# A change to a kernel

A Trainium2 kernel in Tile. Each change is traced through the code before it is run; then its result is given, and at the end why.

## The inputs

From the reference program:

~~~python
D_MODEL = 1024
BATCH = 1
SEQ = 1024
DEPTH = 1
HEAD_DIM = 64
ATTN_WIDTH = D_MODEL // 2
N_ATTN_HEADS = ATTN_WIDTH // HEAD_DIM
N_KV_HEADS = 2
GQA_GROUP = N_ATTN_HEADS // N_KV_HEADS
KV_WIDTH = N_KV_HEADS * HEAD_DIM
N_BRANCH = 3
MLP_WIDTH = D_MODEL - ATTN_WIDTH
MLP_GROUP_DIM = 64
N_MLP_GROUPS = MLP_WIDTH // MLP_GROUP_DIM
MIX_WIDTH = ATTN_WIDTH + MLP_WIDTH
IN_SIZES = (ATTN_WIDTH, KV_WIDTH, KV_WIDTH, KV_WIDTH, KV_WIDTH, KV_WIDTH, KV_WIDTH,
            N_BRANCH * N_ATTN_HEADS, MLP_WIDTH, MLP_WIDTH)
IN_WIDTH = sum(IN_SIZES)
CMP_LEN = 32
CMP_STRIDE = 16
CMP_HIDDEN = 256
SLC_LEN = 64
SLC_TOPK = 16
WINDOW = 512
QBLK = 64
CHUNK = 128
D_FF = -(-8 * D_MODEL // (3 * 256)) * 256
ALPHA = (2.0 * DEPTH) ** 0.25
BETA = (8.0 * DEPTH) ** -0.25
LN_EPS = 1e-5
NEG = -1e30
FORCED_SCORE = 1e6
kernel_name = "hymba_nsa_gmlp_deepnorm_adaln"
_first_inputs = setup_inputs
_narrow_inputs = setup_inputs
~~~

The reference program's inputs, by name, type and shape:

~~~text
x: float32 [1, 1024, 1024]
c: float32 [1, 1024]
w_ada: float32 [1, 1024, 6144]
b_ada: float32 [1, 6144]
w_in: float32 [1, 1024, 2328]
cmp_pos: float32 [1, 2, 32, 64]
cmp_w1: float32 [1, 2, 2048, 256]
cmp_w2: float32 [1, 2, 256, 64]
vn_g: float32 [1, 512]
vn_b: float32 [1, 512]
w_s: float32 [1, 8, 128, 128]
b_s: float32 [1, 8, 128]
out_g: float32 [1, 1024]
w_o: float32 [1, 1024, 1024]
ln1_g: float32 [1, 1024]
ln1_b: float32 [1, 1024]
w1: float32 [1, 1024, 2816]
w3: float32 [1, 1024, 2816]
w2: float32 [1, 2816, 1024]
ln2_g: float32 [1, 1024]
ln2_b: float32 [1, 1024]
~~~

## The kernel

This version passes the check below.

~~~python
from contextlib import ExitStack
import concourse.bass as bass
import concourse.tile as tile
from concourse import mybir
from concourse.masks import make_identity
from concourse._compat import with_exitstack
F32 = mybir.dt.float32
F32R = mybir.dt.float32r
AF = mybir.ActivationFunctionType
ALU = mybir.AluOpType
AX = mybir.AxisListType.X
PSUM = bass.MemoryType.PSUM
S = 1024
D = 1024
NT = 8
NK = 8
NH = 8
FF = 2816
NF = FF // 128
ALPHA = 2.0 ** 0.25
EPS = 1e-5
BIG = 4.0e32
SLOPE = [2.0 ** -(h + 1) for h in range(NH)]
OFF = {"q": 0, "kc": 512, "vc": 640, "ksl": 768, "vsl": 896, "kwn": 1024, "vwn": 1152, "gt": 1280, "u": 1304, "v": 1816}
def f(ap):
    return ap.bitcast(F32)
@with_exitstack
def hymba_kernel(ctx, tc, x, c, w_ada, b_ada, w_in, cmp_pos, cmp_w1, cmp_w2, vn_g, vn_b, w_s, b_s,
                 out_g, w_o, ln1_g, ln1_b, w1, w3, w2, ln2_g, ln2_b, out, dbg=None):
    nc = tc.nc
    x, out = x[0], out[0]
    w_ada, w_in, w_o, w1, w3, w2 = w_ada[0], w_in[0], w_o[0], w1[0], w3[0], w2[0]
    dma = nc.sync.dma_start
    def dump(name, ap):
        if dbg is not None and name in dbg:
            dma(dbg[name], ap)
    cst = ctx.enter_context(tc.tile_pool(name="cst", bufs=1))
    blk = ctx.enter_context(tc.tile_pool(name="blk", bufs=1))
    sml = ctx.enter_context(tc.tile_pool(name="sml", bufs=2))
    pss = ctx.enter_context(tc.tile_pool(name="pss", bufs=2, space=PSUM))
    psg = ctx.enter_context(tc.tile_pool(name="psg", bufs=4, space=PSUM))
    NB = 39
    NR = 5
    marks = []
    def mark(ins):
        marks.append(ins.ins)
    def load(o, i, la=4):
        d = dma(o, i)
        if len(marks) >= la:
            tc.add_manual_dep(d.ins, marks[-la].name,
                              mybir.DependencyInfo(mybir.DependencyClass.NoSync, mybir.DependencyReason.DATA), reason="pace")
        return d
    def RAW(nm="raw"):
        cnt[0] += 1
        return blk.tile([128, 1024], F32, tag="raw", name=f"{nm}{cnt[0]}", bufs=NR)
    cnt = [0]
    def B(shape=(128, 1024), dt=F32, nm="b"):
        cnt[0] += 1
        return blk.tile(list(shape), dt, tag="b", name=f"{nm}{cnt[0]}", bufs=NB)
    def H2(dt=F32, tag="h2", bufs=4):
        tag, bufs = ("pt", 4) if tag[:2] == "pt" else ("h2", 4)
        cnt[0] += 1
        return sml.tile([128, 512], dt, tag=tag, name=f"{tag}{cnt[0]}", bufs=bufs)
    def G(nm="g"):
        cnt[0] += 1
        return psg.tile([128, 512], F32, tag="g", name=f"{nm}{cnt[0]}", bufs=3)
    def mm3(o, lh, rh, start, stop, mk=True):
        nc.tensor.matmul(o, lh[0], rh[0], start=start, stop=False)
        nc.tensor.matmul(o, lh[0], rh[1], start=False, stop=False)
        r = nc.tensor.matmul(o, lh[1], rh[0], start=False, stop=stop)
        if stop and mk:
            mark(r)
    def rnd(e, o, i):
        if e == "A":
            nc.scalar.activation(o, i, AF.Copy)
        elif e == "P":
            nc.gpsimd.tensor_scalar(o, i, 1.0, 0.0, ALU.mult, ALU.add)
        else:
            nc.vector.tensor_copy(o, i)
    def sub(e, o, i, h):
        (nc.gpsimd if e == "P" else nc.vector).tensor_tensor(o, i, f(h), ALU.subtract)
    ident = cst.tile([128, 128], F32, name="ident")
    make_identity(nc, ident)
    ones = cst.tile([128, 128], F32, name="ones")
    nc.vector.memset(ones, 1.0)
    mhalf = cst.tile([128, 1], F32, name="mhalf")
    nc.vector.memset(mhalf, -0.5)
    def rstd(o, v, n, scale):
        nc.vector.tensor_scalar(o, v, scale, EPS, ALU.mult, ALU.add)
        nc.gpsimd.tensor_tensor(o, o, mhalf.to_broadcast([128, n]), ALU.pow)
    rows = cst.tile([88, 128], F32, name="rows")
    dma(rows[0:8], c.rearrange("o (k p) -> (o k) p", p=128))
    dma(rows[8:56], b_ada.rearrange("o (k p) -> (o k) p", p=128))
    dma(rows[56:64], ln1_g.rearrange("o (k p) -> (o k) p", p=128))
    dma(rows[64:72], ln1_b.rearrange("o (k p) -> (o k) p", p=128))
    dma(rows[72:80], out_g.rearrange("o (k p) -> (o k) p", p=128))
    dma(rows[80:88], b_s[0])
    wada = []
    def load_ada(j0, hf, k):
        t = RAW("ada")
        load(t.rearrange("p (a n) -> p a n", a=2),
            w_ada[k * 128:(k + 1) * 128, j0 * 1024:(j0 + 2) * 1024].rearrange("p (a n) -> p a n", a=2)[:, :, hf * 512:(hf + 1) * 512])
        return t
    xt = []
    for t in range(4):
        xb = B(nm="x")
        dma(xb, x[t * 128:(t + 1) * 128])
        xt.append(xb)
    ada0 = [load_ada(0, 0, k) for k in range(NK)]
    pc = G("pc")
    nc.tensor.transpose(out=pc[:, 0:88], in_=rows, identity=ident[0:88, 0:88])
    cols = cst.tile([128, 88], F32, name="cols")
    nc.vector.tensor_copy(cols, pc[:, 0:88])
    bcol, l1g, l1b, og, bs = cols[:, 8:56], cols[:, 56:64], cols[:, 64:72], cols[:, 72:80], cols[:, 80:88]
    cact = cst.tile([128, 8], F32, name="cact")
    nc.scalar.activation(cact, cols[:, 0:8], AF.Tanh, scale=0.5)
    nc.vector.scalar_tensor_tensor(cact, cact, 1.0, cols[:, 0:8], ALU.add, ALU.mult)
    nc.vector.tensor_scalar(cact, cact, 0.5, None, ALU.mult)
    def ada_acc(tiles, acc):
        for k in range(NK):
            if k == 0:
                nc.vector.tensor_scalar(acc, tiles[k], cact[:, 0:1], None, ALU.mult)
            else:
                nc.vector.scalar_tensor_tensor(acc, tiles[k], cact[:, k:k + 1], acc, ALU.mult, ALU.add)
    mod = cst.tile([128, 4, 8], F32, name="mod")
    def ada_cols(acc, hf, m, j0):
        p = G("pm")
        for a in range(2):
            for kk in range(4):
                o = a * 4 + kk
                nc.tensor.matmul(p[:, o:o + 1], acc[:, a * 512 + kk * 128:a * 512 + (kk + 1) * 128], ones[:, 0:1],
                                 start=True, stop=True)
        for a in range(2):
            j = j0 + a
            nc.vector.scalar_tensor_tensor(mod[:, m + a, hf * 4:hf * 4 + 4], p[:, a * 4:a * 4 + 4], float(a),
                                           bcol[:, j * 8 + hf * 4:j * 8 + hf * 4 + 4], ALU.add, ALU.add)
    acc0 = B(nm="acc")
    ada_acc(ada0, acc0)
    ada_cols(acc0, 0, 0, 0)
    ada1 = [load_ada(0, 1, k) for k in range(NK)]
    acc1 = B(nm="acc")
    ada_acc(ada1, acc1)
    ada_cols(acc1, 1, 0, 0)
    for t in range(4, 8):
        xb = B(nm="x")
        dma(xb, x[t * 128:(t + 1) * 128])
        xt.append(xb)
    hH = [B(dt=F32R, nm="hH") for _ in range(NK)]
    hL = [B(dt=F32R, nm="hL") for _ in range(NK)]
    for hf in range(2):
        cs = slice(hf * 512, hf * 512 + 512)
        for k in range(NK):
            p = G("pt")
            for j in range(4):
                nc.tensor.transpose(out=p[:, j * 128:(j + 1) * 128], in_=xt[hf * 4 + j][:, k * 128:(k + 1) * 128],
                                    identity=ident)
            t = H2(tag="hf")
            nc.scalar.activation(t, p, AF.Identity, scale=mod[:, 1, k:k + 1], bias=mod[:, 0, k:k + 1])
            rnd("P", hH[k][:, cs], t)
            sub("V", hL[k][:, cs], t, hH[k][:, cs])
    def split_w_ws(src, j0, eh="P", el="V"):
        raw = RAW()
        load(raw.rearrange("p (k n) -> p k n", k=NK), src[:, j0:j0 + 128].rearrange("(k p) n -> p k n", p=128))
        h, l = B(dt=F32R, nm="wH"), B(dt=F32R, nm="wL")
        rnd(eh, h, raw)
        sub(el, l, raw, h)
        return h, l
    def split_w_ts(src, j0, n, per, eh="P", el="V"):
        res = []
        for k0 in range(0, NK, per):
            m = min(per, NK - k0)
            raw = RAW()
            for (s0, s1, d0) in j0:
                load(raw[:, :per * n].rearrange("p (k n) -> p k n", n=n)[:, :m, d0:d0 + s1 - s0],
                    src[k0 * 128:(k0 + m) * 128, s0:s1].rearrange("(k p) n -> p k n", p=128))
            h, l = B(dt=F32R, nm="wH"), B(dt=F32R, nm="wL")
            rnd(eh, h[:, :m * n], raw[:, :m * n])
            sub(el, l[:, :m * n], raw[:, :m * n], h[:, :m * n])
            for i in range(m):
                res.append((h[:, i * n:(i + 1) * n], l[:, i * n:(i + 1) * n]))
        return res
    def proj_ts(t, w, n, o):
        sl = slice(t * 128, (t + 1) * 128)
        for k in range(NK):
            mm3(o, (hH[k][:, sl], hL[k][:, sl]), w[k], k == 0, k == NK - 1)
    def proj_ws(w, hf, o):
        cs = slice(hf * 512, hf * 512 + 512)
        for k in range(NK):
            ws = slice(k * 128, (k + 1) * 128)
            mm3(o, (w[0][:, ws], w[1][:, ws]), (hH[k][:, cs], hL[k][:, cs]), k == 0, k == NK - 1)
    vngb = B(nm="vngb")
    vng, vnb = vngb[:, 0:512], vngb[:, 512:1024]
    dma(vng, vn_g[0:1].to_broadcast([128, 512]))
    dma(vnb, vn_b[0:1].to_broadcast([128, 512]))
    def g64(ap):
        return ap.rearrange("p (g d) -> p g d", d=64)
    def bc64(ap, n):
        return ap.unsqueeze(2).to_broadcast([128, n, 64])
    ws_raw = B(nm="ws")
    dma(ws_raw.rearrange("p (g s) -> p g s", g=8), w_s[0].rearrange("g t s -> t g s"))
    nc.gpsimd.affine_select(out=ws_raw.rearrange("p (g s) -> p g s", g=8), in_=ws_raw.rearrange("p (g s) -> p g s", g=8),
                            pattern=[[0, 8], [-1, 128]], compare_op=ALU.is_ge, fill=0.0, base=0, channel_multiplier=1)
    wsH, wsL = B(dt=F32R, nm="wsH"), B(dt=F32R, nm="wsL")
    for a in range(2):
        p = G("pws")
        for g in range(4):
            nc.tensor.transpose(out=p[:, g * 128:(g + 1) * 128], in_=ws_raw[:, (a * 4 + g) * 128:(a * 4 + g + 1) * 128],
                                identity=ident)
        sl = slice(a * 512, a * 512 + 512)
        rnd("A", wsH[:, sl], p)
        sub("V", wsL[:, sl], p, wsH[:, sl])
    wv = split_w_ts(w_in, [(OFF["v"], OFF["v"] + 512, 0)], 512, 2)
    vnH = [[None] * 2 for _ in range(2)]
    vnL = [[None] * 2 for _ in range(2)]
    for t in range(NT):
        a, b = t // 4, t % 4
        if b % 2 == 0:
            vnH[a][b // 2], vnL[a][b // 2] = B(dt=F32R, nm="vnH"), B(dt=F32R, nm="vnL")
        o = G("pv")
        proj_ts(t, wv, 512, o)
        gv = H2(tag="gv", bufs=2)
        nc.scalar.activation(gv, o, AF.Gelu_apprx_tanh)
        st = sml.tile([128, 16], F32, name="st")
        nc.vector.tensor_reduce(out=st[:, 0:8], in_=g64(gv), op=ALU.add, axis=AX)
        nc.vector.tensor_scalar(st[:, 0:8], st[:, 0:8], 1.0 / 64, None, ALU.mult)
        nc.gpsimd.tensor_tensor(g64(gv), g64(gv), bc64(st[:, 0:8], 8), ALU.subtract)
        sq = H2(tag="sq", bufs=2)
        nc.scalar.activation(sq, gv, AF.Square)
        nc.vector.tensor_reduce(out=st[:, 8:16], in_=g64(sq), op=ALU.add, axis=AX)
        rstd(st[:, 8:16], st[:, 8:16], 8, 1.0 / 64)
        nc.vector.tensor_tensor(g64(gv), g64(gv), bc64(st[:, 8:16], 8), ALU.mult)
        nc.gpsimd.tensor_tensor(gv, gv, vng, ALU.mult)
        nc.gpsimd.tensor_tensor(gv, gv, vnb, ALU.add)
        sl = slice((b % 2) * 512, (b % 2) * 512 + 512)
        rnd("A", vnH[a][b // 2][:, sl], gv)
        sub("V", vnL[a][b // 2][:, sl], gv, vnH[a][b // 2][:, sl])
    wu = split_w_ts(w_in, [(OFF["u"], OFF["u"] + 512, 0)], 512, 2)
    ym = []
    for t in range(NT):
        if t % 2 == 0:
            yb = B(nm="ym")
            ym += [yb[:, 0:512], yb[:, 512:1024]]
            ym_blocks = yb
        o = G("pu")
        proj_ts(t, wu, 512, o)
        nc.scalar.activation(ym[t], o, AF.Gelu_apprx_tanh)
        if t % 2 == 0:
            continue
        a, b2 = t // 4, (t % 4) // 2
        vh, vl = vnH[a][b2], vnL[a][b2]
        for g in range(0, 8, 4):
            o = pss.tile([128, 1024], F32, tag="s", name=f"psv{t}_{g}")
            for gg in range(4):
                oo = o[:, gg * 256:gg * 256 + 128]
                ws = slice((g + gg) * 128, (g + gg + 1) * 128)
                pick = lambda v: v.rearrange("p (n g d) -> p n g d", n=2, d=64)[:, :, g + gg, :]
                mm3(oo, (wsH[:, ws], wsL[:, ws]), (pick(vh), pick(vl)), True, True, False)
            for gg in range(4):
                yv = ym_blocks.rearrange("p (n g d) -> p n g d", n=2, d=64)[:, :, g + gg, :]
                nc.vector.scalar_tensor_tensor(yv, o[:, gg * 256:gg * 256 + 128].rearrange("p (n d) -> p n d", d=64),
                                               bs[:, g + gg:g + gg + 1], yv, ALU.add, ALU.mult)
    def rms(y, n, st, e):
        sq = H2(tag="sq", bufs=2)
        nc.scalar.activation(sq[:, :n * 64], y, AF.Square)
        nc.vector.tensor_reduce(out=st[:, 0:n], in_=g64(sq[:, :n * 64]), op=ALU.add, axis=AX)
        rstd(st[:, 0:n], st[:, 0:n], n, 1.0 / 64)
        e.tensor_tensor(g64(y), g64(y), bc64(st[:, 0:n], n), ALU.mult)
    for t in range(NT):
        st = sml.tile([128, 16], F32, name="st")
        rms(ym[t], 8, st, nc.gpsimd)
    for t in range(NT):
        dump(f"ym{t}", ym[t])
    def ada_sec(j0):
        accs = []
        for hf in range(2):
            acc = B(nm="acc")
            ada_acc([load_ada(j0, hf, k) for k in range(NK)], acc)
            accs.append(acc)
        return accs
    def load_ada1(j, k):
        t = RAW("ada")
        load(t, w_ada[k * 128:(k + 1) * 128, j * 1024:(j + 1) * 1024])
        return t
    def ada_row(j, o):
        acc = B(nm="acc")
        ada_acc([load_ada1(j, k) for k in range(NK)], acc)
        br = RAW("br")
        load(br[0:1], b_ada[0:1, j * 1024:(j + 1) * 1024])
        nc.vector.tensor_tensor(acc[0:1], acc[0:1], br[0:1], ALU.add)
        for hf in range(2):
            p = G("pr")
            nc.tensor.matmul(p, ones, acc[:, hf * 512:hf * 512 + 512], start=True, stop=True)
            nc.vector.tensor_scalar(o[:, hf * 512:hf * 512 + 512], p, 1.0, None, ALU.add)
    g1r = B(nm="g1r")
    ada_row(2, g1r)
    a34 = ada_sec(3)
    for hf in range(2):
        ada_cols(a34[hf], hf, 2, 3)
    g2r = B(nm="g2r")
    ada_row(5, g2r)
    dump("mod", mod.rearrange("p a b -> p (a b)"))
    dump("g1r", g1r)
    A2 = cst.tile([128, 8], F32, name="A2")
    B2 = cst.tile([128, 8], F32, name="B2")
    nc.vector.tensor_tensor(A2, l1g, mod[:, 3, :], ALU.mult)
    nc.vector.tensor_tensor(B2, l1b, mod[:, 3, :], ALU.mult)
    nc.vector.tensor_tensor(B2, B2, mod[:, 2, :], ALU.add)
    posr = cst.tile([64, 64], F32, name="posr")
    dma(posr, cmp_pos[0].rearrange("a l d -> (a l) d"))
    posd = cst.tile([64, 2, 64], F32, name="posd")
    nc.vector.tensor_copy(posd[:, 0], posr)
    nc.vector.tensor_copy(posd[:, 1], posr)
    p = G("pp")
    nc.tensor.transpose(out=p[:, 0:64], in_=posd.rearrange("p a d -> p (a d)"), identity=ident[0:64, 0:64])
    posT = cst.tile([128, 64], F32, name="posT")
    nc.vector.tensor_copy(posT, p[:, 0:64])
    kcH = cst.tile([128, 2, 64], F32R, name="kcH")
    kcL = cst.tile([128, 2, 64], F32R, name="kcL")
    vcm = [cst.tile([128, 128], F32R, name=f"vcm{i}") for i in range(2)]
    for a in range(2):
        wk = split_w_ws(w_in, OFF["kc" if a == 0 else "vc"])
        kT = B(nm="kT")
        for hf in range(2):
            o = G("pk")
            proj_ws(wk, hf, o)
            rnd("A", kT[:, hf * 512:hf * 512 + 512], o)
        bb = [B(nm="blk") for _ in range(2)]
        for q in range(2):
            bv = bb[q].rearrange("p (l v n) -> p l v n", l=8, v=2)
            nc.vector.memset(bv[:, :, :, 63:64], 0.0)
            for lp in range(2):
                for kv in range(2):
                    src = kT[kv * 64:kv * 64 + 64, :]
                    base = src[:, q * 16 + lp:q * 16 + lp + 1]
                    iv = bass.AP(tensor=base.tensor, offset=base.offset, ap=[list(base.ap[0]), [2, 8], [16, 63]])
                    pv = posT[kv * 64:kv * 64 + 64, a * 32 + q * 16 + lp:a * 32 + q * 16 + lp + 15:2]
                    eng = nc.vector if kv else nc.gpsimd
                    eng.tensor_tensor(bv[lp * 64:lp * 64 + 64, :, kv, 0:63], iv, pv.unsqueeze(2).to_broadcast([64, 8, 63]), ALU.add)
        hid = G("hid")
        for q in range(2):
            bH, bL = B(dt=F32R, nm="bH"), B(dt=F32R, nm="bL")
            rnd("A", bH, bb[q])
            sub("V", bL, bb[q], bH)
            for l4 in range(0, 8, 4):
                raw = RAW()
                r0 = (q * 8 + l4) * 128
                load(raw.rearrange("p (l n) -> p l n", l=4), cmp_w1[0, a, r0:r0 + 512].rearrange("(l p) n -> p l n", p=128))
                cH, cL = B(dt=F32R, nm="cH"), B(dt=F32R, nm="cL")
                rnd("P", cH, raw)
                sub("V", cL, raw, cH)
                for l in range(4):
                    s1 = slice((l4 + l) * 128, (l4 + l + 1) * 128)
                    s2 = slice(l * 256, (l + 1) * 256)
                    mm3(hid[:, 0:256], (bH[:, s1], bL[:, s1]), (cH[:, s2], cL[:, s2]),
                        q == 0 and l4 + l == 0, q == 1 and l4 + l == 7)
        hs = sml.tile([128, 256], F32, name="hs", bufs=1)
        nc.scalar.activation(hs, hid[:, 0:256], AF.Gelu_apprx_tanh)
        p = G("ph")
        for i in range(2):
            nc.tensor.transpose(out=p[:, i * 128:(i + 1) * 128], in_=hs[:, i * 128:(i + 1) * 128], identity=ident)
        hT = sml.tile([128, 2, 128], F32, name="hT", bufs=1)
        nc.vector.tensor_copy(hT.rearrange("p a n -> p (a n)"), p[:, 0:256])
        w2a = sml.tile([128, 2, 64], F32, name="w2a")
        dma(w2a, cmp_w2[0, a].rearrange("(i p) d -> p i d", p=128))
        p = G("pk2")
        if a == 0:
            w2d = sml.tile([128, 2, 2, 64], F32, name="w2d")
            for i in range(2):
                nc.vector.tensor_copy(w2d[:, :, i, :], w2a)
            for i in range(2):
                nc.tensor.matmul(p[:, 0:128], w2d[:, i].rearrange("p a d -> p (a d)"), hT[:, i, :], start=(i == 0), stop=(i == 1))
            kf = kcH.rearrange("p v n -> p (v n)")
            rnd("A", kf, p[:, 0:128])
            sub("V", kcL.rearrange("p v n -> p (v n)"), p[:, 0:128], kf)
        else:
            for i in range(2):
                nc.tensor.matmul(p[:, 0:64], hT[:, i, :], w2a[:, i, :], start=(i == 0), stop=(i == 1))
            for kv in range(2):
                src = p[kv * 64:kv * 64 + 64, 0:64]
                for z in range(2):
                    d = vcm[kv][z * 64:z * 64 + 64]
                    rnd("A", d[:, 0:64], src)
                v0 = vcm[kv][kv * 64:kv * 64 + 64]
                for z in range(2):
                    sub("V", vcm[kv][z * 64:z * 64 + 64, 64:128], src, v0[:, 0:64])
    dump("kcH", f(kcH.rearrange("p v n -> p (v n)")))
    dump("vc0", f(vcm[0]))
    dump("vc1", f(vcm[1]))
    KH, KL = {}, {}
    for br, nm in ((0, "ksl"), (1, "kwn")):
        wk = split_w_ws(w_in, OFF[nm])
        KL[br] = B(dt=F32R, nm="KL")
        for kv in range(2):
            KH[br, kv] = B(dt=F32R, nm="KH")
        for hf in range(2):
            cs = slice(hf * 512, hf * 512 + 512)
            o = G("pk")
            proj_ws(wk, hf, o)
            for kv in range(2):
                ps = slice(kv * 64, kv * 64 + 64)
                po = slice(64 - kv * 64, 128 - kv * 64)
                rnd("A", KH[br, kv][ps, cs], o[ps])
                sub("V", KL[br][ps, cs], o[ps], KH[br, kv][ps, cs])
                rnd("A" if kv else "V", KH[br, kv][po, cs], o[ps])
    vg = [(OFF["vsl"], OFF["vsl"] + 128, 0), (OFF["vwn"], OFF["vwn"] + 152, 128)]
    wvg = split_w_ts(w_in, vg, 280, 3)
    V = []
    gate = cst.tile([128, 8, 24], F32, name="gate")
    for t in range(NT):
        if t % 2 == 0:
            vb = B(dt=F32R, nm="V")
            V += [vb[:, 0:512], vb[:, 512:1024]]
        o = G("pvg")
        proj_ts(t, wvg, 280, o[:, 0:280])
        vv = V[t].rearrange("p (b z d) -> p b z d", b=4, z=2)
        ov = o[:, 0:256].rearrange("p (b d) -> p b d", d=64)
        rnd("A", vv[:, :, 0, :], ov)
        sub("V", vv[:, :, 1, :], ov, vv[:, :, 0, :])
        nc.scalar.activation(gate[:, t, :], o[:, 256:280], AF.Tanh, scale=0.5)
    gv2 = gate.rearrange("p t g -> p (t g)")
    nc.vector.tensor_scalar(gv2, gv2, 0.5, 0.5, ALU.mult, ALU.add)
    g0 = gate[:, 0, :].rearrange("p (h b) -> p h b", b=3)[:, :, 0]
    nc.gpsimd.affine_select(out=g0, in_=g0, pattern=[[0, 8]], compare_op=ALU.is_ge, fill=0.0, base=-31, channel_multiplier=1)
    dump("gate", gv2)
    Q = [None] * NH
    for pr in range(4):
        raw = RAW()
        rv = raw.rearrange("p (k a n) -> p k a n", k=NK, a=2)
        for a in range(2):
            j0 = (pr + 4 * a) * 64
            load(rv[:, :, a, :], w_in[:, j0:j0 + 64].rearrange("(k p) n -> p k n", p=128))
        wq = (B(dt=F32R, nm="wH"), B(dt=F32R, nm="wL"))
        rnd("P", wq[0], raw)
        sub("V", wq[1], raw, wq[0])
        for a in range(2):
            Q[pr + 4 * a] = B(dt=F32R, nm="Q")
        for hf in range(2):
            cs = slice(hf * 512, hf * 512 + 512)
            o = G("pq")
            proj_ws(wq, hf, o)
            for a in range(2):
                h = pr + 4 * a
                sc = 0.125 / SLOPE[h]
                ps = slice(a * 64, a * 64 + 64)
                po = slice(64 - a * 64, 128 - a * 64)
                nc.scalar.activation(Q[h][ps, cs], o[ps], AF.Copy, scale=sc)
                nc.vector.scalar_tensor_tensor(Q[h][po, cs], o[ps], sc, f(Q[h][ps, cs]), ALU.mult, ALU.subtract)
    dump("Q0", f(Q[0]))
    dump("Q5", f(Q[5]))
    distm = B(nm="distm")
    dwc = B(nm="dwc")
    nc.gpsimd.iota(distm, pattern=[[1, 1024]], base=-896, channel_multiplier=-1, allow_small_or_imprecise_dtypes=True)
    distw = dwc[:, 0:640]
    nc.gpsimd.affine_select(out=distm, in_=distm, pattern=[[-1, 1024]], compare_op=ALU.is_ge, fill=-BIG, base=896,
                            channel_multiplier=1)
    nc.gpsimd.affine_select(out=distw, in_=distm[:, 384:1024], pattern=[[1, 640]], compare_op=ALU.is_ge, fill=-BIG,
                            base=511 - 512, channel_multiplier=-1)
    distc = dwc[:, 640:760]
    nc.gpsimd.iota(distc, pattern=[[16, 120]], base=31 - 896, channel_multiplier=-1, allow_small_or_imprecise_dtypes=True)
    nc.gpsimd.affine_select(out=distc, in_=distc, pattern=[[-16, 120]], compare_op=ALU.is_ge, fill=-BIG, base=896 - 31,
                            channel_multiplier=1)
    dump("distm", distm)
    dump("distw", distw)
    dump("distc", distc)
    def softmax(P, ps, master, slope, nm, den):
        nc.vector.tensor_tensor_reduce(out=P, in0=ps, in1=master, scale=-slope, scalar=3.0e38, op0=ALU.add, op1=ALU.min,
                                       accum_out=nm)
        nc.scalar.activation(P, P, AF.Exp, scale=-1.0, bias=nm, accum_out=den)
    Y = []
    for i in range(NT):
        if i % 2 == 0:
            yb = B(nm="y")
            Y += [yb[:, 0:512], yb[:, 512:1024]]
        qs = slice(i * 128, (i + 1) * 128)
        for kv in range(2):
            hs4 = range(kv * 4, kv * 4 + 4)
            ot = psg.tile([128, 512], F32, tag="ot", name=f"ot{i}_{kv}", bufs=1)
            gv3 = gate[:, i, :].rearrange("p (h b) -> p h b", b=3)[:, kv * 4:kv * 4 + 4, :]
            kq = slice(kv * 64, kv * 64 + 64)
            for br in (0, 2, 1):
                st = sml.tile([128, 3, 4], F32, name="ast", bufs=4)
                if br == 0:
                    W, J0, J1 = 64, 0, 0
                elif br == 1:
                    W, J0, J1 = (i + 1) * 128, 0, i + 1
                else:
                    W, J0, J1 = min(i + 1, 5) * 128, max(0, i - 4), i + 1
                Ps = []
                if br == 0:
                    Pc = sml.tile([128, 4, 64], F32, name="Pc", bufs=2)
                    ps = pss.tile([128, 1024], F32, tag="s", name=f"pc{i}_{kv}")
                for hh, h in enumerate(hs4):
                    if br == 0:
                        o = ps[:, hh * 256:hh * 256 + 256]
                        bcv = lambda a: a[:, kv:kv + 1, :].to_broadcast([128, 4, 64])
                        nc.tensor.matmul(o, Q[h][:, qs], bcv(kcH), start=True, stop=False)
                        nc.tensor.matmul(o, Q[h][:, qs], bcv(kcL), start=False, stop=True)
                        P = Pc[:, hh, :]
                        softmax(P, o[:, 0:64], distc[:, 56 - 8 * i:120 - 8 * i], SLOPE[h], st[:, 0, hh:hh + 1], st[:, 1, hh:hh + 1])
                    else:
                        ps = pss.tile([128, 1024], F32, tag="s", name=f"ps{i}_{h}_{br}")
                        p0 = 128 if W == 640 else 0
                        for n0, n1 in ((p0, min(512, max(W, 256))), (512, p0 + W)):
                            if n1 <= n0:
                                continue
                            ks = slice(J0 * 128 + n0 - p0, J0 * 128 + n1 - p0)
                            nc.tensor.matmul(ps[:, n0:n1], Q[h][:, qs], KH[br - 1, kv][:, ks], start=True, stop=False)
                            nc.tensor.matmul(ps[:, n0:n1], Q[h][kq, qs], KL[br - 1][kq, ks], start=False, stop=True)
                        P = B(nm="P")[:, 0:W]
                        m = distm[:, 1024 - W:1024] if br == 1 else distw[:, 640 - W:640]
                        softmax(P, ps[:, p0:p0 + W], m, SLOPE[h], st[:, 0, hh:hh + 1], st[:, 1, hh:hh + 1])
                    Ps.append(P)
                nc.vector.reciprocal(st[:, 2, :], st[:, 1, :])
                nc.vector.tensor_tensor(st[:, 2, :], st[:, 2, :], gv3[:, :, br], ALU.mult)
                if br == 0:
                    nc.gpsimd.tensor_tensor(Pc, Pc, st[:, 2, :].unsqueeze(2).to_broadcast([128, 4, 64]), ALU.mult)
                    pt = G("ptc")
                    for hh in range(4):
                        nc.tensor.transpose(out=pt[0:64, hh * 128:(hh + 1) * 128], in_=Pc[:, hh, :], identity=ident)
                    pc2 = H2(dt=F32R, tag="ptH", bufs=2)
                    rnd("A", pc2[0:64], pt[0:64])
                    sub("V", pc2[64:128], pt[0:64], pc2[0:64])
                    nc.tensor.matmul(ot, vcm[kv], pc2, start=True, stop=False)
                else:
                    for hh in range(4):
                        nc.gpsimd.tensor_scalar(Ps[hh], Ps[hh], st[:, 2, hh:hh + 1], None, ALU.mult)
                    for j in range(J0, J1):
                        pt = G("ptp")
                        for hh in range(4):
                            nc.tensor.transpose(out=pt[:, hh * 128:(hh + 1) * 128], in_=Ps[hh][:, (j - J0) * 128:(j - J0 + 1) * 128],
                                                identity=ident)
                        ph, pl = H2(dt=F32R, tag="ptH", bufs=2), H2(dt=F32R, tag="ptL", bufs=2)
                        rnd("A", ph, pt)
                        sub("V", pl, pt, ph)
                        vs = V[j][:, ((br - 1) * 2 + kv) * 128:((br - 1) * 2 + kv + 1) * 128]
                        last = br == 1 and j == J1 - 1
                        nc.tensor.matmul(ot, vs, ph, start=False, stop=False)
                        lastpv = nc.tensor.matmul(ot, vs, pl, start=False, stop=last)
            mark(lastpv)
            os_ = H2(tag="os", bufs=2)
            nc.scalar.activation(os_, ot, AF.Copy)
            po = G("po")
            for hh in range(4):
                nc.tensor.transpose(out=po[:, hh * 128:(hh + 1) * 128], in_=os_[:, hh * 128:(hh + 1) * 128], identity=ident)
            nc.vector.tensor_reduce(out=Y[i][:, kv * 256:kv * 256 + 256].rearrange("p (h d) -> p h d", d=64),
                                    in_=po.rearrange("p (h z d) -> p h d z", z=2, d=64), op=ALU.add, axis=AX)
        dump(f"ya{i}", Y[i])
        st = sml.tile([128, 16], F32, name="st")
        rms(Y[i], 8, st, nc.gpsimd)
    wo = []
    for k in range(NK):
        raw = RAW("wor")
        load(raw, w_o[k * 128:(k + 1) * 128])
        nc.vector.scalar_tensor_tensor(raw, raw, og[:, k:k + 1], g1r, ALU.mult, ALU.mult)
        h, l = B(dt=F32R, nm="woH"), B(dt=F32R, nm="woL")
        rnd("P", h, raw)
        sub("V", l, raw, h)
        wo.append((h, l))
    lag = B(nm="lag")
    load(lag, ln1_g[0:1].to_broadcast([128, 1024]))
    nc.gpsimd.tensor_scalar(lag, lag, ALPHA, None, ALU.mult)
    lab = B(nm="lab")
    load(lab, ln1_b[0:1].to_broadcast([128, 1024]))
    nc.gpsimd.tensor_scalar(lab, lab, ALPHA, None, ALU.mult)
    def ln(r, z):
        st6 = sml.tile([128, 2, 6], F32, name="st6")
        mv = sml.tile([128, 4], F32, name="mv")
        for a in range(2):
            nc.vector.bn_stats(st6[:, a, :], r[:, a * 512:a * 512 + 512])
        nc.vector.bn_aggr(mv[:, 0:2], st6)
        rstd(mv[:, 2:3], mv[:, 1:2], 1, 1.0)
        nc.vector.scalar_tensor_tensor(mv[:, 3:4], mv[:, 0:1], -1.0, mv[:, 2:3], ALU.mult, ALU.mult)
        nc.scalar.activation(z, r, AF.Identity, scale=mv[:, 2:3], bias=mv[:, 3:4])
    R, Z = [], []
    h2H, h2L = {}, {}
    for t in range(NT):
        yH, yL = B(dt=F32R, nm="yH"), B(dt=F32R, nm="yL")
        for a in range(2):
            p = G("py")
            for j in range(4):
                nc.tensor.transpose(out=p[:, j * 128:(j + 1) * 128], in_=(ym[t] if a else Y[t])[:, j * 128:(j + 1) * 128],
                                    identity=ident)
            sl = slice(a * 512, a * 512 + 512)
            rnd("A", yH[:, sl], p)
            sub("V", yL[:, sl], p, yH[:, sl])
        xr = B(nm="xr")
        load(xr, x[t * 128:(t + 1) * 128])
        for hf in range(2):
            o = G("pwo")
            cs = slice(hf * 512, hf * 512 + 512)
            for k in range(NK):
                ks = slice(k * 128, k * 128 + 128)
                mm3(o, (yH[:, ks], yL[:, ks]), (wo[k][0][:, cs], wo[k][1][:, cs]), k == 0, k == NK - 1)
            nc.vector.scalar_tensor_tensor(xr[:, cs], xr[:, cs], ALPHA, o, ALU.mult, ALU.add)
        z = B(nm="z")
        ln(xr, z)
        Z.append(z)
        r = B(nm="R")
        nc.gpsimd.tensor_tensor(r, z, lag, ALU.mult)
        nc.gpsimd.tensor_tensor(r, r, lab, ALU.add)
        R.append(r)
        dump(f"R{t}", r)
        if t % 4 == 3:
            hf = t // 4
            for k in range(NK):
                if k % 2 == 0:
                    b1, b2 = B(dt=F32R, nm="h2H"), B(dt=F32R, nm="h2L")
                cs = slice((k % 2) * 512, (k % 2) * 512 + 512)
                h2H[hf, k], h2L[hf, k] = b1[:, cs], b2[:, cs]
                p = G("pz")
                for j in range(4):
                    nc.tensor.transpose(out=p[:, j * 128:(j + 1) * 128], in_=Z[hf * 4 + j][:, k * 128:(k + 1) * 128],
                                        identity=ident)
                tt = H2(tag="hf")
                nc.scalar.activation(tt, p, AF.Identity, scale=A2[:, k:k + 1], bias=B2[:, k:k + 1])
                rnd("P", h2H[hf, k], tt)
                sub("V", h2L[hf, k], tt, h2H[hf, k])
    def load_up(src, g):
        ra = []
        for a in range(2):
            raw = RAW()
            ra.append(raw)
            load(raw.rearrange("p (k n) -> p k n", k=4),
                src[a * 512:(a + 1) * 512, g * 256:(g + 1) * 256].rearrange("(k p) n -> p k n", p=128))
        return ra
    def split_up(ra, ff, el):
        h, l = B(dt=F32R, nm="wH"), B(dt=F32R, nm="wL")
        for a in range(2):
            iv = ra[a].rearrange("p (k n) -> p k n", k=4)[:, :, ff * 128:(ff + 1) * 128]
            hv = h[:, a * 512:a * 512 + 512].rearrange("p (k n) -> p k n", k=4)
            lv = l[:, a * 512:a * 512 + 512].rearrange("p (k n) -> p k n", k=4)
            rnd("A", hv, iv)
            sub(el, lv, iv, hv)
        return h, l
    l2g = l2b = None
    NG = NF // 2
    for g in range(NG):
        r1, r3 = load_up(w1, g), load_up(w3, g)
        acts = []
        for ff in range(2):
            s1 = split_up(r1, ff, "P")
            s3 = split_up(r3, ff, "P")
            aH, aL = B(dt=F32R, nm="aH"), B(dt=F32R, nm="aL")
            acts.append((aH, aL))
            for hf in range(2):
                cs = slice(hf * 512, hf * 512 + 512)
                o = []
                for w in (s1, s3):
                    p = G("pf")
                    for k in range(NK):
                        ws = slice(k * 128, k * 128 + 128)
                        mm3(p, (w[0][:, ws], w[1][:, ws]), (h2H[hf, k], h2L[hf, k]), k == 0, k == NK - 1)
                    o.append(p)
                s = H2(tag="hf")
                nc.scalar.activation(s, o[0], AF.Silu)
                nc.vector.tensor_tensor(s, s, o[1], ALU.mult)
                rnd("P", aH[:, cs], s)
                sub("V", aL[:, cs], s, aH[:, cs])
        w2s = []
        for ff in range(2):
            raw = RAW("w2r")
            r0 = (g * 2 + ff) * 128
            load(raw, w2[r0:r0 + 128])
            nc.vector.tensor_tensor(raw, raw, g2r, ALU.mult)
            h, l = B(dt=F32R, nm="w2H"), B(dt=F32R, nm="w2L")
            rnd("P", h, raw)
            sub("V", l, raw, h)
            w2s.append((h, l))
        if g == NG - 1:
            l2g = B(nm="l2g")
            load(l2g, ln2_g[0:1].to_broadcast([128, 1024]))
            l2b = B(nm="l2b")
            load(l2b, ln2_b[0:1].to_broadcast([128, 1024]))
        for t in range(NT):
            ts_ = slice(t * 128, t * 128 + 128)
            for hf in range(2):
                cs = slice(hf * 512, hf * 512 + 512)
                o = pss.tile([128, 1024], F32, tag="s", name=f"pd{g}_{t}_{hf}")[:, 0:512]
                for ff in range(2):
                    aH, aL = acts[ff]
                    mm3(o, (aH[:, ts_], aL[:, ts_]), (w2s[ff][0][:, cs], w2s[ff][1][:, cs]), ff == 0, ff == 1)
                nc.vector.tensor_tensor(R[t][:, cs], R[t][:, cs], o, ALU.add)
            if g == NG - 1:
                z = B(nm="zo")
                ln(R[t], z)
                nc.vector.tensor_tensor(z, z, l2g, ALU.mult)
                nc.gpsimd.tensor_tensor(z, z, l2b, ALU.add)
                dma(out[t * 128:(t + 1) * 128], z)
_INS = ["x", "c", "w_ada", "b_ada", "w_in", "cmp_pos", "cmp_w1", "cmp_w2", "vn_g", "vn_b", "w_s", "b_s",
        "out_g", "w_o", "ln1_g", "ln1_b", "w1", "w3", "w2", "ln2_g", "ln2_b"]
def kernel(**inputs):
    import numpy as _np
    import concourse.bacc as _bacc
    from concourse.bass_utils import run_bass_kernel_spmd as _run
    nc = _bacc.Bacc("TRN2", target_bir_lowering=False, num_devices=1)
    arrays, args = {}, []
    for name in _INS:
        a = _np.ascontiguousarray(inputs[name])
        arrays[f"in_{name}"] = a
        args.append(nc.dram_tensor(f"in_{name}", a.shape, mybir.dt.from_np(a.dtype), kind="ExternalInput").ap())
    o = nc.dram_tensor("out_0", (1, S, D), F32, kind="ExternalOutput").ap()
    with tile.TileContext(nc) as tc:
        hymba_kernel(tc, *args, o)
    r = _run(nc, [arrays], core_ids=[0])
    return r.results[0]["out_0"]
~~~

## The check

Each version is built for the chip and then run in the instruction-level simulator with its race detector on. The run must end, and the outputs must be finite and agree with the reference within bounds. A version can fail by a data race, a semaphore race, a deadlock, NaN or inf, wrong values, a read of memory that it has not written, or a refusal by the build. The simulator fills memory that was never written with NaN and refuses most reads of bytes that still belong to an earlier tile. Tile gives a tile its slot at its first write; tiles of one tag take their slots in the order in which the code first writes them, while other ready work may be reordered; a deadlock over slots is found when the kernel is built.

## Change 1, to the kernel above

~~~diff
--- before.py
+++ after.py
@@ -67,6 +67,7 @@
     def mm3(o, lh, rh, start, stop, mk=True):
         nc.tensor.matmul(o, lh[0], rh[0], start=start, stop=False)
         nc.tensor.matmul(o, lh[0], rh[1], start=False, stop=False)
+        nc.tensor.matmul(o, lh[1], rh[1], start=False, stop=False)
         r = nc.tensor.matmul(o, lh[1], rh[0], start=False, stop=stop)
         if stop and mk:
             mark(r)
~~~

### Trace

1. The diff has one hunk. In `mm3` a fourth matmul is added between the second and the old third: `nc.tensor.matmul(o, lh[1], rh[1], start=False, stop=False)`. It writes the same `o` in PSUM, reads `lh[1]` and `rh[1]` from SBUF, and adds no tile, tag, semaphore or slice. Its effect reaches every caller of `mm3`: `proj_ts`, `proj_ws`, the spatial gate, the compression MLP, the output projection, the FFN up and the FFN down.

2. Are both operands written before the first read at each call? In `proj_ts`, `lh[1]` is `hL[k][:, sl]`, filled by `sub("V", hL[k][:, cs], t, hH[k][:, cs])` for both halves; `rh[1]` is the second of each pair from `split_w_ts`, filled by `sub(el, l[:, :m * n], ...)`. With n=280 and per=3, the last trip has k0=6, m=2, so columns 0..559 are written and only i=0,1 are appended. Nothing past 560 is read. `proj_ws` uses `w[1]` and `hL`, both complete 128x1024 blocks.

3. The remaining callers follow. In the gate, `wsL` is filled for a=0,1 and `vl` gets both 512-wide halves before the odd t reads it. Compression uses `bL` and `cL`, each filled whole by `sub`. The output projection uses `yL` (a=0,1) and `wo[k][1]`. FFN up uses `w[1]` (both halves from `split_up`) and `h2L[hf, k]`. FFN down uses `aL` (hf 0,1) and `w2s[ff][1]`. In every case the old body already read `rh[1]` in its second matmul and `lh[1]` in its last, under the same names and slices, so no new bytes are touched.

4. Shapes and dtypes: all of these tiles are `F32R`, so no mixed dtype arises. In the gate, `pick(vl)` is [128, 2, 64], 128 columns into `oo`, 128 wide. For the compression, `cL[:, s2]` is 256 columns into `hid[:, 0:256]`. For the FFN, 512 columns is one bank. The pairing of `lh[1]` with `rh[1]` contracts over the same 128 partitions, as the three old pairs did.

5. Accumulation flags: does the extra write break a group? For `proj_ts`, k=0 gives start on the first matmul, then three with start=False; k=1..6 use start=False for all four; k=7 closes on the old last one with stop=True. The Trainium skill's PSUM page says a matmul without `first_mm` adds where the bit is set. The first matmul of the group set those columns, so the new one adds.

6. The gate is the tight case: four groups in a 1024-wide `pss` tile, two per 2 KiB bank (columns 0 and 256 in bank 0, 512 and 768 in bank 1). The second group's start clears the bank's bits. Could the new matmul of group 0 land after that and overwrite its partial sum? It sits before group 0's own stop matmul in program order and writes the same `oo`, so it lies in the chain between the second matmul and the stop. Its inputs `wsL` and `vl` are already those of its neighbours, so it becomes ready once both of them are. TensorE completes matmuls in program order, per the same page, and a cleared bit would not alter finished data. The suspicion closes on its place inside the group.

7. Arithmetic: H and L sum to the source up to rounding, so (H1+L1)(H2+L2) has four products, and the old body dropped L1·L2. The new term is that missing one, once per k, with positive sign. It is tiny, second order in the residual, and moves the result towards the exact product. Could it double count? The four pairs are (0,0), (0,1), (1,1), (1,0), all distinct. The attention score matmuls do not go through `mm3`.

8. Ordering and slots: `mark(r)` still records the last matmul, so `load` pacing counts the same marks. No tile is allocated, and the releases of `lh[1]` and `rh[1]` still wait on their readers, with `lh[1]` still last read by `r`. The reader of `o` still follows the same stop matmul on the same tile. Only PE time grows, by about a third in these groups.

9. Weighing: no fault was found. The riskiest new access is the extra accumulation into `oo` in a bank shared by two gate groups; it is closed by its `start=False` and its position ahead of `r` within the group. The forecast is that the outputs agree with the reference, marginally closer than before.

Verdict before the run: it passes the check (chance of passing: 96 in 100).

### Result

The version deadlocked.

~~~text
DeadlockException: Deadlock detected!
Tile ps0_1_2_2753 (needed by I-2754, InstMatmult from kernel.py::508) is waiting for a slot of tag 's' of pool 'pss' (bufs=2); all of that tag's slots are held by pc0_0_2717, ps0_0_2_2747.
Tile wL321_2621 (needed by I-2623, InstTensorTensor from kernel.py::82) is waiting for a slot of tag 'b' of pool 'blk' (bufs=39); all of that tag's slots are held by KH265_1885, KH266_1886, KH273_1972, KH274_1973, KL264_1884, KL272_1971, Q301_2375, Q302_2376, Q308_2458, Q309_2459, Q315_2541, Q316_2542, V286_2074, V289_2147, V292_2220, V295_2293, g1r160_1313, g2r193_1420, hH30_183, hH31_184, hH32_185, hH33_186, hH34_187, hH35_188, hH36_189, hH37_190, hL38_191, hL39_192, hL40_193, hL41_194, hL42_195, hL43_196, hL44_197, hL45_198, wH320_2620, ym140_813, ym143_924, ym146_1035, ym149_1146.
If the tiles on a line above must be live at the same time, raise bufs= for their tag or give some of them another tag.
  line 703, in kernel: with tile.TileContext(nc) as tc:
~~~

## Trying a fix

The 39 holders of tag 'b' are 16 `hH`/`hL`, 6 `KH`/`KL`, 4 `V`, 4 `ym`, `g1r`, `g2r`, 6 `Q` and `wH320`. `wL321` is the low half of the `pr` = 3 weights in the Q loop and needs a 40th slot. All `hH`/`hL` blocks still serve that projection. Before the change, `hL[k]` was multiplied only by `w[0]`. The one with `hL[0]` can run without `wL` in each half, so it likely ran first for both halves and freed an `hL` slot. The added `lh[1]`, `rh[1]` matmul makes `hL[0]`, too, wait for `wL321`, which waits for a slot. `pc0_0` needs `Q[3]` and `ps0_0_2` needs a later `P`, so tag 's' only follows. A repair can supply one 'b' slot; trading one 4 KiB 'raw' slot for it keeps the product everywhere and SBUF use unchanged.

~~~diff
--- before.py
+++ after.py
@@ -40,6 +40,6 @@
     pss = ctx.enter_context(tc.tile_pool(name="pss", bufs=2, space=PSUM))
     psg = ctx.enter_context(tc.tile_pool(name="psg", bufs=4, space=PSUM))
-    NB = 39
-    NR = 5
+    NB = 40
+    NR = 4
     marks = []
     def mark(ins):
~~~

With 40 slots, 38 long-lived blocks plus `wH320` and `wL321` fit; both projections finish into two of three 'g' tiles, then free the slots for `Q[3]` and `Q[7]`. The output projection at t = 7 fitted 39. The new risk is four 'raw' slots: the FFN holds exactly four for `r1` and `r3`, and their splits need no fifth. SBUF total stays equal. A changed schedule is the remaining doubt, and it weighs little. Chance of passing: 88 in 100.

The patched version passed the check.

The pass confirms that one more `b` slot ends the wait for `wL321`, and that four `raw` slots are enough. The patch cures the fault: the added product stays in every `mm3` call, no order is added, and the total of the tags `b` and `raw` in the pool `blk` stays at 44 blocks of 4 KiB. The run does not show the earlier order of the matmuls, which the try rightly calls likely, and a simulator pass settles nothing about the chip.

## Why change 1 failed

The rule, from the code and the deadlock message, is that a slot frees only after all readers of its tile have run. Before the change, `hL[0]` could be released before `wL` existed: its remaining readers were the second matmul of k=0 in each `hf`, both needing only `wH320` of the two weight tiles, and the two groups write separate `g` tiles. That order is likely, as the only one found that fits the pass.

On a chip. The build stops while the instructions are being ordered, so no program exists and nothing reaches a chip.

The trace in hindsight. Step 8 went wrong. It says "the releases of `lh[1]` and `rh[1]` still wait on their readers, with `lh[1]` still last read by `r`", and names the last reader of `lh[1]` alone. Its "Only PE time grows" fails for the same reason, and step 9's "no fault was found" rests on it. For `rh[1]`, the last reader in the group moved from a matmul that needs `lh[0]` to one that needs `lh[1]`.

Step 3 holds that "no new bytes are touched", but pairing two tiles in one matmul adds a dependency between them.

No step counted the `b` slots. A plain count at `pr` = 3 gives 40 against 39, so the passing kernel had to free a tile before `wL` was first written. That would have pointed at `hL`. The patched version meets the plain count there and no longer needs that early release.

The space argument in step 1, that the line "adds no tile", was thus not enough. The flag and shape checks in steps 4 to 6 do not bear on the failure.

To carry over. When an added instruction reads two existing tiles together, check whether the release of one now waits for the first write of the other, and count the live tiles of their tag against `bufs` at the tightest allocation. Adding no tile does not keep a full pool safe.
